# A change to a kernel

A Trainium2 kernel in Tile for eight cores. Each change is traced through the code before it is run; then its result is given, and at the end why.

## The reference

~~~python
import math
import jax, jax.numpy as jnp
from jax import lax
import numpy as np
D_MODEL = 2048
BATCH = 1
SEQ = 512
DEPTH = 1
EPS = 1e-6
MLA_HEADS = 8
QK_NOPE_DIM = 128
QK_ROPE_DIM = 64
V_HEAD_DIM = 128
QK_HEAD_DIM = QK_NOPE_DIM + QK_ROPE_DIM
Q_LORA_RANK = 512
KV_LORA_RANK = 512
MLA_WIDTH = MLA_HEADS * V_HEAD_DIM
CONV_GROUPS = 8
CONV_GROUP_DIM = 128
CONV_WIDTH = CONV_GROUPS * CONV_GROUP_DIM
MIX_WIDTH = MLA_WIDTH + CONV_WIDTH
CONV_KERNEL = 3
ROPE_THETA = 10000.0
Q_BLOCK = 128
IN_SPLITS = (Q_LORA_RANK, KV_LORA_RANK, QK_ROPE_DIM, CONV_WIDTH, CONV_WIDTH, CONV_WIDTH)
IN_WIDTH = sum(IN_SPLITS)
D_FF = 5632
kernel_name = "hymba_mla_shortconv_convffn_encoder_block"
def rmsnorm(x, g):
    xf = x.astype(jnp.float32)
    y = xf * lax.rsqrt(jnp.mean(xf * xf, axis=-1, keepdims=True) + EPS)
    return (y * g.astype(jnp.float32)).astype(x.dtype)
def conv3_centred(h, w):
    hp = jnp.pad(h, ((0, 0), (1, 1), (0, 0)))
    return hp[:, :-2] * w[0] + hp[:, 1:-1] * w[1] + hp[:, 2:] * w[2]
def rope_tables(seq, dim, dtype):
    pos = jnp.arange(seq, dtype=jnp.float32)
    inv_freq = 1.0 / (ROPE_THETA ** (jnp.arange(0, dim, 2, dtype=jnp.float32) / dim))
    ang = pos[:, None] * inv_freq[None, :]
    return jnp.cos(ang).astype(dtype), jnp.sin(ang).astype(dtype)
def apply_rope(x, cos, sin):
    half = x.shape[-1] // 2
    x1, x2 = x[..., :half], x[..., half:]
    c = cos[None, :, None, :]
    s = sin[None, :, None, :]
    return jnp.concatenate([x1 * c - x2 * s, x1 * s + x2 * c], axis=-1)
def dense_bidirectional_attention(q, k, v):
    b, s, h, dqk = q.shape
    dv = v.shape[-1]
    nb = s // Q_BLOCK
    scale = 1.0 / math.sqrt(dqk)
    qb = q.reshape(b, nb, Q_BLOCK, h, dqk).transpose(1, 0, 2, 3, 4)
    def one_block(q_blk):
        scores = jnp.einsum('bqhd,bkhd->bhqk', q_blk, k).astype(jnp.float32) * scale
        probs = jax.nn.softmax(scores, axis=-1).astype(v.dtype)
        return jnp.einsum('bhqk,bkhd->bqhd', probs, v)
    out = lax.map(one_block, qb)
    return out.transpose(1, 0, 2, 3, 4).reshape(b, s, h, dv)
def setup_float32(seed: int = 0) -> dict:
    key = jax.random.key(0)
    ks = jax.random.split(key, 20)
    f32 = jnp.float32
    def w(k, shape, fan_in):
        return jax.random.normal(k, shape, f32) * (fan_in ** -0.5)
    def gain(k, shape):
        return 1.0 + 0.02 * jax.random.normal(k, shape, f32)
    L = DEPTH
    return {
        "x": jax.random.normal(ks[0], (BATCH, SEQ, D_MODEL), f32),
        "attn_norm_g": gain(ks[1], (L, D_MODEL)),
        "w_in": w(ks[2], (L, D_MODEL, IN_WIDTH), D_MODEL),
        "q_a_norm_g": gain(ks[3], (L, Q_LORA_RANK)),
        "kv_a_norm_g": gain(ks[4], (L, KV_LORA_RANK)),
        "w_q_b": w(ks[5], (L, Q_LORA_RANK, MLA_HEADS * QK_HEAD_DIM), Q_LORA_RANK),
        "w_kv_b": w(ks[6], (L, KV_LORA_RANK, MLA_HEADS * (QK_NOPE_DIM + V_HEAD_DIM)), KV_LORA_RANK),
        "sc_conv_w": w(ks[7], (L, CONV_KERNEL, CONV_WIDTH), CONV_KERNEL),
        "out_norm_attn_g": gain(ks[8], (L, MLA_WIDTH)),
        "out_norm_conv_g": gain(ks[9], (L, CONV_WIDTH)),
        "w_o": w(ks[10], (L, MIX_WIDTH, D_MODEL), MIX_WIDTH),
        "ffn_norm_g": gain(ks[11], (L, D_MODEL)),
        "w_ffn_up": w(ks[12], (L, D_MODEL, 2 * D_FF), D_MODEL),
        "ffn_conv_w": w(ks[13], (L, CONV_KERNEL, 2 * D_FF), CONV_KERNEL),
        "ffn_conv_b": 0.01 * jax.random.normal(ks[14], (L, 2 * D_FF), f32),
        "w_ffn_down": w(ks[15], (L, D_FF, D_MODEL), D_FF),
        "final_norm_g": gain(ks[16], (D_MODEL,)),
    }
def reference_float32(x, attn_norm_g, w_in, q_a_norm_g, kv_a_norm_g, w_q_b, w_kv_b,
              sc_conv_w, out_norm_attn_g, out_norm_conv_g, w_o, ffn_norm_g,
              w_ffn_up, ffn_conv_w, ffn_conv_b, w_ffn_down, final_norm_g):
    b, s, _ = x.shape
    cos, sin = rope_tables(s, QK_ROPE_DIM, x.dtype)
    split_points = list(np.cumsum(IN_SPLITS)[:-1])
    for l in range(DEPTH):
        h = rmsnorm(x, attn_norm_g[l])
        z = h @ w_in[l]
        c_q, c_kv, k_rope, gate_b, gate_c, sc_h = jnp.split(z, split_points, axis=-1)
        q = (rmsnorm(c_q, q_a_norm_g[l]) @ w_q_b[l]).reshape(b, s, MLA_HEADS, QK_HEAD_DIM)
        q = jnp.concatenate([q[..., :QK_NOPE_DIM], apply_rope(q[..., QK_NOPE_DIM:], cos, sin)], axis=-1)
        kv = (rmsnorm(c_kv, kv_a_norm_g[l]) @ w_kv_b[l]).reshape(b, s, MLA_HEADS, QK_NOPE_DIM + V_HEAD_DIM)
        k_nope, v = kv[..., :QK_NOPE_DIM], kv[..., QK_NOPE_DIM:]
        k_pe = apply_rope(k_rope[:, :, None, :], cos, sin)
        k = jnp.concatenate([k_nope, jnp.broadcast_to(k_pe, (b, s, MLA_HEADS, QK_ROPE_DIM))], axis=-1)
        attn = dense_bidirectional_attention(q, k, v).reshape(b, s, MLA_WIDTH)
        y_conv = gate_b * conv3_centred(gate_c * sc_h, sc_conv_w[l])
        merged = jnp.concatenate([rmsnorm(attn, out_norm_attn_g[l]),
                                  rmsnorm(y_conv, out_norm_conv_g[l])], axis=-1)
        x = x + merged @ w_o[l]
        h = rmsnorm(x, ffn_norm_g[l])
        u = conv3_centred(h @ w_ffn_up[l], ffn_conv_w[l]) + ffn_conv_b[l]
        g, val = u[..., :D_FF], u[..., D_FF:]
        x = x + (jax.nn.silu(g) * val) @ w_ffn_down[l]
    return rmsnorm(x, final_norm_g)
_first_inputs = setup_float32
def setup_float32(seed=0):
    import zlib
    import numpy as np
    out = dict(_first_inputs(seed))
    spreads = {}
    factors = {'q_a_norm_g': 5.785,
     'kv_a_norm_g': 3.702,
     'out_norm_attn_g': 5.523,
     'out_norm_conv_g': 5.283,
     'ffn_norm_g': 5.075,
     'ffn_conv_b': 8.0,
     'final_norm_g': 2.907}
    for name, (base, spread) in spreads.items():
        noise = np.random.default_rng([zlib.crc32(name.encode()), seed]).standard_normal(out[name].shape)
        drawn = base * np.exp(spread * noise) if base else spread * noise
        out[name] = __import__('jax').numpy.asarray(drawn.astype(out[name].dtype))
    for name, factor in factors.items():
        out[name] = (out[name] * factor).astype(out[name].dtype)
    return out
_narrow_inputs = setup_float32
def setup_float32(seed=0):
    out = dict(_narrow_inputs(seed))
    wider = {'out_norm_attn_g': 3.41, 'out_norm_conv_g': 3.41, 'ffn_conv_b': 3.01, 'final_norm_g': 3.26}
    for name, times in wider.items():
        mean = out[name].mean()
        out[name] = (mean + times * (out[name] - mean)).astype(out[name].dtype)
    return out
_drawn_inputs = setup_float32
def setup_float32(seed=0):
    import zlib
    import numpy as np
    out = dict(_drawn_inputs(seed))
    spreads = {}
    factors = {}
    for name, (base, spread) in spreads.items():
        noise = np.random.default_rng([zlib.crc32(name.encode()), seed]).standard_normal(out[name].shape)
        drawn = base * np.exp(spread * noise) if base else spread * noise
        out[name] = __import__('jax').numpy.asarray(drawn.astype(out[name].dtype))
    for name, factor in factors.items():
        out[name] = (out[name] * factor).astype(out[name].dtype)
    return out
def setup_inputs():
    return {k: jnp.asarray(v).astype(jnp.bfloat16) for k, v in setup_float32(0).items()}
def reference(**inputs):
    out = reference_float32(**{k: v.astype(jnp.float32) for k, v in inputs.items()})
    return jax.tree.map(lambda v: v.astype(jnp.bfloat16), out)
~~~

## The kernel

This version passes the check below. Parts that the changes do not touch are left out, as marked.

~~~python
import math
import ml_dtypes
import numpy as np
from concourse import bass, mybir
BF = mybir.dt.bfloat16
F32 = mybir.dt.float32
HF = mybir.dt.float16
ACTF = mybir.ActivationFunctionType
OP = mybir.AluOpType
AX = mybir.AxisListType
PE = mybir.EngineType.PE
SP = mybir.EngineType.SP
EPS = 1e-6
S8 = ("core_a", "core_b", "hbm")
GROUPS = [list(range(8))]
NT = 4
def input_shard_spec():
    return {
# ... lines 19 to 21 left out
        "sc_conv_w": (None, None, S8),
        "out_norm_attn_g": (None, S8),
        "out_norm_conv_g": (None, S8),
        "w_o": (None, None, S8),
        "ffn_norm_g": (None, S8),
# ... lines 27 to 29 left out
def _tables():
    pos = np.arange(512, dtype=np.float32)
    inv = (1.0 / (10000.0 ** (np.arange(0, 64, 2, dtype=np.float32) / 64))).astype(np.float32)
    ang = pos[None, :] * inv[:, None]
    cos, sin = np.cos(ang), np.sin(ang)
    rope = np.concatenate([cos, cos, -sin, sin], axis=0)
    eye = np.eye(128, dtype=np.float32)
# ... lines 37 to 41 left out
def kernel(tc, ins, outs):
    nc = tc.nc
    out = outs[0]
    V, A, G, T = nc.vector, nc.scalar, nc.gpsimd, nc.tensor
    x = ins["x"]
    w_in = ins["w_in"]
    def dep(later, earlier):
        tc.add_manual_dep(
            later.ins,
            earlier.ins.name,
            mybir.DependencyInfo(mybir.DependencyClass.Sync, mybir.DependencyReason.DATA),
            reason="load order",
        )
    from contextlib import ExitStack
    with ExitStack() as es:
        cp = es.enter_context(tc.sbuf_pool(name="cp", bufs=1))
        ps = es.enter_context(tc.psum_pool(name="ps", bufs=1))
        es.enter_context(tc.manual_schedule(engines={PE, SP, mybir.EngineType.Activation, mybir.EngineType.DVE, mybir.EngineType.Pool}))
        def acc(name, dt=F32, n=512):
            return ps.tile([128, n], dt, name=name, tag="acc", bufs=6)
        def small(name, shape, dt=F32):
            return ps.tile(shape, dt, name=name, tag="small", bufs=2)
        tabb = cp.tile([128, 256], BF, name="tabb")
        eye = tabb[:, 0:128]
        dup = tabb[:, 128:256]
        ropet = cp.tile([128, 512], HF, name="ropet")
# ... lines 68 to 75 stand in the diff
        vec = cp.tile([128, 7], F32, name="vec")
        lvec = cp.tile([128, 8], F32, name="lvec")
        uvec = cp.tile([128, 48], F32, name="uvec")
        wo = cp.tile([128, 16, 256], BF, name="wo")
        UC = (256, 448)
        ug = [cp.tile([128, 16, c], BF, name=f"ug{i}") for i, c in enumerate(UC)]
        uv = [cp.tile([128, 16, c], BF, name=f"uv{i}") for i, c in enumerate(UC)]
# ... lines 83 to 89 stand in the diff
        q1 = p1.__enter__()
        xT = [q1.tile([128, 8, 256], BF, name=f"xT{i}") for i in range(4)]
        rC = q1.tile([128, 8, 66], BF, name="rC")
        xra = q1.tile([64, 8, 256], BF, name="xra")
        xr = q1.tile([128, NT, 256], BF, name="xr")
        xo2 = q1.tile([64, 2048], BF, name="xo2")
        wg = [q1.tile([128, 16, 128], BF, name=f"wg{i}") for i in range(2)]
        wq = q1.tile([128, 4, 256], BF, name="wq")
        wkv = q1.tile([128, 4, 256], BF, name="wkv")
        payx = [q1.tile([128, 256], BF, name=f"payx{i}") for i in range(4)]
# ... lines 100 to 116 stand in the diff
        csq = q1.tile([128, 512], BF, name="csq", tag="csq")
        qa_ = q1
        xo = qa_.tile([128, 1024], BF, name="xo", tag="xo")
        wc = qa_.tile([128, 16, 128], BF, name="wc", tag="wc")
        wkr = qa_.tile([128, 16, 128], BF, name="wkr", tag="wkr")
        sqj = qa_.tile([128, 1024], BF, name="sqj", tag="sqj")
        tab_np, rope_np = _tables()
# ... lines 124 to 131 stand in the diff
            return w_in[0, k0 * 128:k1 * 128, bass.ds(spid * 128 + off, 128)].rearrange("(k p) c -> p k c", p=128)
# ... lines 133 to 142 stand in the diff
            nc.sync.dma_start(out=urow[3 * h:3 * h + 3, :], in_=cw[h, :, bass.ds(spid * 704, 704)])
        nc.sync.dma_start(out=urow[6:8, :], in_=cb[:, bass.ds(spid * 704, 704)])
        V.memset(onesb[:], 1.0)
# ... lines 146 to 160 stand in the diff
        P2 = "R p f -> S p R f"
        def rsqrt(dst, src):
            G.tensor_tensor(dst, src, mhalf[0:src.shape[0], 0:src.shape[-1]], OP.pow)
        def bc(name, r, dst, pool):
            hl = pool.tile([128, 2 * NT], BF, name=f"hl_{name}")
            hilo(hl[:], r, NT)
            for t in range(NT):
                for s in range(2):
                    T.matmul(dst[:, t * 128:(t + 1) * 128], hl[:, s * NT + t:s * NT + t + 1].to_broadcast([128, 128]), eye,
                             start=(s == 0), stop=(s == 1))
        pg = small("pg", [128, 16], BF)
        T.transpose(pg[:], garow[:], eye[0:16, 0:16])
        V.tensor_copy(ga[:], pg[:])
        for i in range(4):
            pt = acc(f"pt{i}", BF, 256)
            for b in range(2):
# ... lines 177 to 197 stand in the diff
        warm(4)
        mse = q1.tile([128, 1], F32, name="mse")
        V.tensor_copy(mse[:], pss[:])
        rxo = q1.tile([128, 1], F32, name="rxo")
        rsqrt(rxo[:], mse[:])
        V.tensor_copy(payc[:, 64:65], rxo[:])
        V.tensor_copy(payc[:, 65:66], rxo[:])
        prx = small("prx", [128, 64])
        T.matmul(prx[:], payc[0:64, 64:65].to_broadcast([64, 128]), eye[0:64, 0:64], start=True, stop=True)
        lastx = V.tensor_copy(payc[:, 0:64], prx[:])
        bcast(c1, 0, rC, payc, P2)
        d = nc.sync.dma_start(out=wkv[:], in_=ins["w_kv_b"][0].rearrange("(k p) c -> p k c", p=128))
        dep(d, lastx)
        nc.sync.dma_start(out=ropet[:], in_=rope_d[:, :])
        rxb = rC[:, :, 0:64]
        pl = small("pl", [128, 8], BF)
        T.transpose(pl[:], lrow[:], eye[0:8, 0:8])
        V.tensor_copy(lvec[:], pl[:])
        G.tensor_copy(gcol[:], lvec[:, bass.ds(gpid, 1)])
        goa, goc, gf = vec[:, 0:1], vec[:, 1:2], vec[:, 2:4]
# ... lines 218 to 237 stand in the diff
            lastc = V.scalar_tensor_tensor(
                pay1[:, hs].rearrange("p (r t) -> p r t", r=4), pc[h][:].rearrange("p (r t) -> p r t", r=4), gcol[:],
                rxb[:, 4 * h:4 * h + 4, :], OP.mult, OP.mult)
            bcast(c1, (1, 15)[h], r1[:, :, hs], pay1[:, hs], P2)
            A.activation(csq[:, hs], pc[h][:], ACTF.Square)
        d = nc.sync.dma_start(out=wkr[:, :, 0:64], in_=w_in[0, :, 1024:1088].rearrange("(k p) c -> p k c", p=128))
        dep(d, lastc)
# ... lines 245 to 254 stand in the diff
        nc.sync.dma_start(out=xo2[:], in_=x[0, :, :])
        nc.sync.dma_start(out=wg[0][:, 0:8, :], in_=win(1088 + 1024, 0, 8))
        pv = small("pv", [128, 7], BF)
        T.transpose(pv[:], vrow[:], eye[0:7, 0:7])
        V.tensor_copy(vec[:], pv[:])
        pz = {}
        def conv_mm(i, n0=0, n1=16):
            if i not in pz:
                pz[i] = acc(f"pz{i}")
            for n in range(n0, n1):
                k = n
                T.matmul(pz[i][:], wg[i][:, k, :], xk(k), start=(n == 0), stop=(n == 15))
        qb = q1
        qn = qb.tile([128, 512], HF, name="qn", tag="qn")
        qa = qb.tile([128, 512], HF, name="qa")
        kn = qb.tile([128, 512], HF, name="kn")
        vv = qb.tile([128, NT, 128], BF, name="vv")
        ssq = qb.tile([128, 2, NT], F32, name="ssq")
        ssq8 = ssq[:].rearrange("p a b -> p (a b)")
        rqk = qb.tile([128, 2, NT], F32, name="rqk")
        rqs = qb.tile([128, NT], F32, name="rqs")
# ... lines 276 to 278 left out
        for h in range(2):
            hs = slice(256 * h, 256 * h + 256)
            for k in range(4):
                T.matmul(pkn[:, hs], wkv[:, k, 0:128], r1[:, 4 + k, hs], start=(k == 0), stop=(k == 3))
            for t in (2 * h, 2 * h + 1):
                for k in range(4):
                    T.matmul(pvv[:, t * 128:(t + 1) * 128], r1[:, 4 + k, t * 128:(t + 1) * 128], wkv[:, k, 128:256],
                             start=(k == 0), stop=(k == 3))
        G.tensor_copy(ropeo[:], ropet[:, bass.ds(gpid * 64, 64)])
        V.tensor_tensor(roperx[:], ropeo[:], payc[:, 0:64], OP.mult)
        def q_stat(i):
            sumr(ssq[:, i, :], rs[:, 4 * i:4 * i + 4, :], NT)
            rsqrt(rqk[:, i, :], ssq[:, i, :])
        q_stat(1)
        V.tensor_copy(wkr[:, :, 64:96], wkr[:, :, 32:64])
        V.tensor_copy(wkr[:, :, 96:128], wkr[:, :, 0:32])
# ... lines 295 to 301 stand in the diff
        kro = q1.tile([128, 64], HF, name="kro")
        V.tensor_tensor(kro[:], pk[:], roperx[:], OP.mult)
        pk2 = small("pk2", [128, 64])
        T.matmul(pk2[:], dup, kro[:], start=True, stop=True)
        lastk = V.tensor_copy(payk[:], pk2[:])
        bcast(c1, 3, rk, payk, P2)
        q_stat(0)
        rkvb = qb.tile([128, 512], F32, name="rkvb", tag="rkvb")
        A.copy(rkvb[:], prkv[:])
        pqn = acc("pqn")
        for k in range(4):
            T.matmul(pqn[:], wq[:, k, 0:128], r1[:, k, :], start=(k == 0), stop=(k == 3))
        A.copy(qn[:], pqn[:])
        V.tensor_copy(wq[:, :, 192:224], wq[:, :, 160:192])
        V.tensor_copy(wq[:, :, 224:256], wq[:, :, 128:160])
        V.tensor_tensor(kn[:], pkn[:], rkvb[:], OP.mult)
# ... lines 318 to 320 left out
        V.tensor_scalar(rqs[:], rqk[:, 0, :], 1.0 / math.sqrt(192.0), None, OP.mult)
        for h in range(2):
            hs = slice(256 * h, 256 * h + 256)
            V.tensor_tensor(qa[:, hs], pqa[:, hs], rope[:, hs], OP.mult)
        for t in range(NT):
            A.activation(vv[:, t, :], pvv[:, t * 128:(t + 1) * 128], ACTF.Copy, scale=rkv[:, t:t + 1])
        G.tensor_tensor(rx2[:].rearrange("p (r t) -> p r t", r=8), rxb, rxb, OP.mult)
        inc = c1.remote_dma_broadcast_einops(xra[:], xo2[:], remote_sem=c1.sems[12], rearrange="R p (S c) -> S p R c")
        c1.wait_inc(c1.sems[12], inc, acquire=[xra[:]])
        w_up = ins["w_ffn_up"]
        def wup(base, c0, n):
            return w_up[0, :, bass.ds(spid * 704 + base + c0, n)].rearrange("(k p) c -> p k c", p=128)
        d = nc.sync.dma_start(out=wg[0][:, 8:16, :], in_=win(1088 + 1024, 8, 16))
        dep(d, lastk)
        nc.sync.dma_start(out=wg[1][:], in_=win(1088 + 2048))
        wg.append(q1.tile([128, 16, 128], BF, name="wg2", tag="wc"))
        nc.sync.dma_start(out=wg[2][:], in_=win(1088))
        nc.sync.dma_start(out=wo[:], in_=ins["w_o"][0].rearrange("(k p) c -> p k c", p=128))
        nc.sync.dma_start(out=ug[0][:], in_=wup(0, 0, 256))
        mx = qb.tile([128, NT], F32, name="mx")
        nb = qb.tile([128, NT], F32, name="nb")
        sm = qb.tile([128, NT], F32, name="sm")
        ri = qb.tile([128, NT], F32, name="ri")
        pr = [qb.tile([128, 512], BF, name=f"pr{t}") for t in range(NT)]
        pT = qb.tile([128, NT, 512], BF, name="pT", tag="wkr")
        def soft_a(t):
            ss = acc(f"ss{t}")
            c = slice(t * 128, (t + 1) * 128)
            T.matmul(ss[:], qn[:, c], kn[:], start=True, stop=False)
            T.matmul(ss[:], qa[:, c], rk[:].rearrange("p r c -> p (r c)"), start=False, stop=True)
            V.tensor_reduce(mx[:, t:t + 1], ss[:], AX.X, OP.max)
            V.scalar_tensor_tensor(nb[:, t:t + 1], mx[:, t:t + 1], -1.0, rqs[:, t:t + 1], OP.mult, OP.mult)
            A.activation(pr[t][:], ss[:], ACTF.Exp, bias=nb[:, t:t + 1], scale=rqs[:, t:t + 1],
                         accum_out=sm[:, t:t + 1])
        def soft_b(t):
            V.reciprocal(ri[:, t:t + 1], sm[:, t:t + 1])
            V.tensor_scalar(pr[t][:], pr[t][:], ri[:, t:t + 1], None, OP.mult)
# ... lines 358 to 366 left out
        zs0 = qb.tile([128, 512], F32, name="zs0", tag="rkvb")
        tp = qb.tile([128, 514], BF, name="tp")
        cu = qb.tile([128, 512], F32, name="cu")
        osq = qb.tile([128, 512], BF, name="osq")
        def pv_t(t):
            pp = acc("pp", BF, 512)
            for k in range(NT):
                T.transpose(pp[:, k * 128:(k + 1) * 128], pr[t][:, k * 128:(k + 1) * 128], eye)
            A.copy(pT[:, :, t * 128:(t + 1) * 128], pp[:].rearrange("p (k c) -> p k c", k=NT))
        def pv_a(h):
            po = acc("po", F32, 256)
            hs = slice(h * 256, (h + 1) * 256)
            for k in range(NT):
                T.matmul(po[:], vv[:, k, :], pT[:, k, hs], start=(k == 0), stop=(k == NT - 1))
            A.activation(osq[:, hs], po[:], ACTF.Square, scale=1024 ** -0.5)
            V.tensor_scalar(payo[h][:, 0:256], po[:], goa, None, OP.mult)
        def pv_b(h):
            pos = small("pos", [128, 2])
# ... lines 385 to 391 stand in the diff
        V.tensor_tensor(zs0[:], pz[0][:], rx2[:], OP.mult)
        pv_t(0)
        pv_t(1)
        conv_mm(1, 0, 4)
        pv_a(0)
        pv_t(2)
        pv_t(3)
        conv_mm(1, 4, 8)
        lasto = pv_b(0)
        pv_a(1)
        conv_mm(1, 8, 12)
        pv_b(1)
        conv_mm(1, 12, 16)
        V.memset(tp[:, 0:1], 0.0)
        V.memset(tp[:, 513:514], 0.0)
        V.tensor_tensor(tp[:, 1:513], pz[1][:], zs0[:], OP.mult)
        for h in range(2):
            c0 = 256 * h
            A.mul(cu[:, c0:c0 + 256], tp[:, 1 + c0:257 + c0], scw[:, 1:2])
        def conv_cu(h):
            c0 = 256 * h
# ... lines 413 to 420 stand in the diff
            for n in range(n0, n1):
                k = n
                T.matmul(pz2[h][:], wg[2][:, k, :], xk(k)[:, 4 * h:4 * h + 4, :], start=(n == 0), stop=(n == 15))
        gate_b(0)
        for hh in range(2):
            G.tensor_copy(xr[64 * hh:64 * hh + 64, :, :], xra[:, hh:8:2, :])
        yv = qb.tile([128, 512], BF, name="yv", tag="csq")
        ysq = qb.tile([128, 512], BF, name="ysq", tag="qn")
        def y_a(h):
            hs = slice(h * 256, (h + 1) * 256)
            V.tensor_tensor(yv[:, hs], pz2[h][:], cu[:, hs], OP.mult)
            A.activation(ysq[:, hs], yv[:, hs], ACTF.Square, scale=1024 ** -0.5)
            V.tensor_scalar(payy[h][:, 0:256], yv[:, hs], goc, None, OP.mult)
        def y_b(h):
            pys = small("pys", [128, 2])
# ... lines 436 to 460 stand in the diff
            for k in range(8):
                T.matmul(pat[t][:], ro[h][:, k, j * 128:(j + 1) * 128], wo[:, k, :], start=(k == 0), stop=(k == 7))
        def attn_ev(t):
            V.scalar_tensor_tensor(xc[:, t, :], pat[t][:], ra[:, t:t + 1], xr[:, t, :], OP.mult, OP.add)
        def conv_mm2(t):
            h, j = divmod(t, 2)
            pcv[t] = acc(f"pcv{t}", F32, 256)
            for k in range(8):
# ... lines 469 to 475 stand in the diff
        p2 = {}
        def x2_tr(t):
            p2[t] = acc(f"p2{t}", BF, 256)
# ... lines 479 to 487 stand in the diff
        def x2_fp(t):
            V.scalar_tensor_tensor(x2[:, t, :], pcv[t][:], rc[:, t:t + 1], xc[:, t, :], OP.mult, OP.add)
        w_dn = ins["w_ffn_down"]
        def load_wd(j):
            return nc.sync.dma_start(
                out=wd[:, j, :, :],
# ... lines 494 to 506 stand in the diff
        T.transpose(pu[:, 40:48], urow[:, 576:704], eye[0:8, 0:8])
        V.tensor_copy(uvec[:], pu[:])
        pm = small("pm", [64, 8], BF)
        T.transpose(pm[:], urow[:, 640:704], eye[0:8, 0:8])
        um = cp.tile([128, 4], F32, name="um")
        V.tensor_copy(um[0:64, 0:3], pm[:, 0:3])
# ... lines 513 to 535 stand in the diff
        conv_mm2(2)
        conv_ev2(2)
        conv_mm2(3)
        x2_tr(2)
        conv_ev2(3)
        last2 = x2_send(2)
        x2_fp(2)
        x2_fp(3)
        r2 = cp.tile([128, NT], F32, name="r2")
        r2hl = cp.tile([128, 8], BF, name="r2hl")
        pr2 = acc("pr2")
# ... lines 547 to 553 stand in the diff
            for j in range(2):
                t = 2 * h + j
                for s in range(2):
                    c = 4 * h + 2 * s + j
                    T.matmul(pr2[:, t * 128:(t + 1) * 128], r2hl[:, c:c + 1].to_broadcast([128, 128]), eye,
                             start=(s == 0), stop=(s == 1))
            A.copy(r2b[:, h * 256:(h + 1) * 256], pr2[:, h * 256:(h + 1) * 256])
        pus = {}
        def up_mm(j, gate, halves=(0, 1), ks=range(16)):
            if (j, gate) not in pus:
                pus[(j, gate)] = acc(f"pu{j}{int(gate)}")
            pu_ = pus[(j, gate)]
            if j < 5:
                w = (ug if gate else uv)[0 if j < 2 else 1]
                c0 = (j if j < 2 else j - 2) * 128
            else:
                w, c0 = wmix, 0
            for h in halves:
                for k in ks:
                    T.matmul(pu_[:, h * 256:(h + 1) * 256], w[:, k, c0:c0 + 128], r3[h][:, k // 2, :, (k % 2) * 128:(k % 2) * 128 + 128],
# ... lines 574 to 576 left out
        x2_tr(3)
        last3 = x2_send(3)
        up_mm(0, True, (0,), range(8, 16))
        d = nc.sync.dma_start(out=uv[0][:], in_=wup(5632, 0, 256))
        dep(d, last3)
        nc.sync.dma_start(out=ug[1][:], in_=wup(0, 256, 448))
        nc.sync.dma_start(out=uv[1][:], in_=wup(5632, 256, 448))
        for j in range(5):
            load_wd(j)
        for half in range(2):
            nc.sync.dma_start(
                out=wdh[64 * half:64 * half + 64, :, :],
                in_=w_dn[0].rearrange("(m h q) c -> h q m c", h=2, q=704)[half, 640:704])
        nc.sync.dma_start(out=gfin[:], in_=ins["final_norm_g"][:].unsqueeze(0).to_broadcast([128, 256]))
        r2_stat(0)
        r2_stat(1)
        cc.close()
        p1.__exit__(None, None, None)
# ... lines 595 to 606 stand in the diff
            V.memset(prs[i][:, 513:514], 0.0)
        cnt = [0]
        wmix = q2.tile([128, 16, 128], BF, name="wmix")
        def up_ew(pu_, w0, w1, w2, bb, name):
            p = prs[cnt[0] % 3]
            cnt[0] += 1
            u = q2.tile([128, 512], F32, name=f"u_{name}", tag="u", bufs=4)
            V.tensor_tensor(p[:, 1:513], pu_[:], r2b[:], OP.mult)
            A.activation(u[:], p[:, 1:513], ACTF.Identity, scale=w1, bias=bb)
            V.scalar_tensor_tensor(u[:], p[:, 0:512], w0, u[:], OP.mult, OP.add)
            V.scalar_tensor_tensor(u[:], p[:, 2:514], w2, u[:], OP.mult, OP.add)
            return u
        def silu(dst, src):
            A.activation(dst, src, ACTF.Silu)
# ... lines 621 to 623 left out
        def gate_ew(j):
            u = up_ew(pus[(j, True)], *taps(j, 0), f"g{j}")
            s = q2.tile([128, 512], BF, name=f"sg{j}", tag="sg", bufs=3)
            silu(s[:], u[:])
            sg[j] = s
        def val_ew(j):
            u = up_ew(pus[(j, False)], *taps(j, 1), f"v{j}")
            V.tensor_tensor(av[j][:], u[:], sg[j][:], OP.mult)
            bcast(c2, j, ar[j], av[j], P2)
# ... lines 633 to 646 left out
            gate_ew(j)
        for j in (2, 3):
            up_mm(j, False)
            val_ew(j)
        up_mm(5, True)
        u = up_ew(pus[(5, True)], um[:, 0:1], um[:, 1:2], um[:, 2:3], um[:, 3:4], "m")
        s = q2.tile([128, 512], BF, name="sg5", tag="sg", bufs=3)
        silu(s[64:128, :], u[0:64, :])
        V.tensor_tensor(av[5][64:128, :], u[64:128, :], s[64:128, :], OP.mult)
        inc = c2.remote_dma_broadcast_einops(ar[5][64:128], av[5][64:128], remote_sem=c2.sems[5], repeat=P2)
        c2.wait_inc(c2.sems[5], inc, acquire=[ar[5][64:128]])
        up_mm(4, True)
        gate_ew(4)
# ... lines 660 to 667 stand in the diff
            t, c0, n = parts[i]
            ts = slice(t * 128, t * 128 + 128)
            nr = 8 if j < 5 else 4
            for r in range(nr):
                if j < 5:
                    lhs, rhs = ar[j][:, r, ts], wd[:, j, r, c0:c0 + n]
                else:
                    lhs, rhs = ar[5][:, 2 * r + 1, ts], wdh[:, r, c0:c0 + n]
                T.matmul(pd[i][:], lhs, rhs, start=i not in started, stop=last and r == nr - 1, skip_group_check=True)
                started.add(i)
# ... lines 678 to 711 stand in the diff
        for i in range(LAST + 2):
# ... lines 713 to 720 stand in the diff
~~~

## The check

Each version is built for the chip and then run in the instruction-level simulator with its race detector on. The run must end, and the outputs must be finite and agree with the reference within bounds. A version can fail by a data race, a semaphore race, a deadlock, NaN or inf, wrong values, a read of memory that it has not written, or a refusal by the build. The simulator fills memory that was never written with NaN and refuses most reads of bytes that still belong to an earlier tile. Tile gives a tile its slot at its first write; tiles of one tag take their slots in the order in which the code first writes them, while other ready work may be reordered; a deadlock over slots is found when the kernel is built.

## Change 1, to the kernel above

~~~diff
--- before.py
+++ after.py
@@ -68,8 +68,7 @@
         rope = ropet[:]
         onesb = cp.tile([128, 128], BF, name="onesb")
         mhalf = cp.tile([128, 8], F32, name="mhalf")
-        garow = cp.tile([16, 128], BF, name="garow")
-        vrow = cp.tile([7, 128], BF, name="vrow")
+        garow = cp.tile([16, 128], BF, name="garow", tag="garow")
         lrow = cp.tile([8, 128], BF, name="lrow")
         urow = cp.tile([8, 704], BF, name="urow")
         ga = cp.tile([128, 16], F32, name="ga")
@@ -83,7 +82,7 @@
         wd = cp.tile([128, 5, 8, 256], BF, name="wd")
         wdh = cp.tile([128, 4, 256], BF, name="wdh")
         gfin = cp.tile([128, 256], BF, name="gfin")
-        r3 = [cp.tile([128, 8, 2, 258], BF, name=f"r3{h}") for h in range(2)]
+        r3 = [cp.tile([128, 8, 2, 260], BF, name=f"r3{h}") for h in range(2)]
         x2 = cp.tile([128, NT, 256], F32, name="x2")
         r2b = cp.tile([128, 512], F32, name="r2b")
         p1 = tc.sbuf_pool(name="p1", bufs=1)
@@ -100,17 +99,18 @@
         payc = q1.tile([128, 66], BF, name="payc")
         pay1 = q1.tile([128, 512], HF, name="pay1")
         r1 = q1.tile([128, 8, 512], HF, name="r1")
-        pays = q1.tile([128, 8], BF, name="pays")
-        rs = q1.tile([128, 8, 8], BF, name="rs")
+        pays = q1.tile([128, 16], BF, name="pays")
+        rs = q1.tile([128, 8, 16], BF, name="rs")
         payk = q1.tile([128, 64], HF, name="payk")
         rk = q1.tile([128, 8, 64], HF, name="rk")
-        payy = [q1.tile([128, 260], BF, name=f"payy{h}") for h in range(2)]
-        ry = [q1.tile([128, 8, 260], BF, name=f"ry{h}") for h in range(2)]
-        payo = [q1.tile([128, 260], BF, name=f"payo{h}") for h in range(2)]
-        ro = [q1.tile([128, 8, 260], BF, name=f"ro{h}") for h in range(2)]
-        pay3 = [q1.tile([128, 258], BF, name=f"pay3{t}") for t in range(NT)]
+        payy = [q1.tile([128, 264], BF, name=f"payy{h}") for h in range(2)]
+        ry = [q1.tile([128, 8, 264], BF, name=f"ry{h}") for h in range(2)]
+        payo = [q1.tile([128, 264], BF, name=f"payo{h}") for h in range(2)]
+        ro = [q1.tile([128, 8, 264], BF, name=f"ro{h}") for h in range(2)]
+        pay3 = [q1.tile([128, 260], BF, name=f"pay3{t}") for t in range(NT)]
         rx2 = q1.tile([128, 512], F32, name="rx2")
         rx4 = q1.tile([128, NT], F32, name="rx4")
+        rx4s = q1.tile([128, NT], F32, name="rx4s")
         gcol = q1.tile([128, 1], F32, name="gcol")
         ropeo = q1.tile([128, 64], F32, name="ropeo")
         roperx = q1.tile([128, 64], F32, name="roperx")
@@ -124,8 +124,8 @@
         tab_d = nc.inline_tensor(tab_np, name="tabs")
         rope_d = nc.inline_tensor(rope_np, name="ropes")
         spid = nc.sync.partition_id()
+        A.dma_start(out=xo[:], in_=x[0].rearrange("t (h c) -> h t c", h=2))
         A.dma_start(out=tabb[:], in_=tab_d[:, :])
-        A.dma_start(out=xo[:], in_=x[0].rearrange("t (h c) -> h t c", h=2))
         A.dma_start(out=garow[:], in_=ins["attn_norm_g"][0].rearrange("(k p) -> k p", p=128))
         gpid = nc.gpsimd.partition_id()
         def win(off, k0=0, k1=16):
@@ -133,10 +133,6 @@
         nc.sync.dma_start(out=wc[:], in_=win(0))
         A.dma_start(out=lrow[0:4, :], in_=ins["q_a_norm_g"][0].rearrange("(k p) -> k p", p=128))
         A.dma_start(out=lrow[4:8, :], in_=ins["kv_a_norm_g"][0].rearrange("(k p) -> k p", p=128))
-        nc.sync.dma_start(out=vrow[0:1, :], in_=ins["out_norm_attn_g"][:, :])
-        nc.sync.dma_start(out=vrow[1:2, :], in_=ins["out_norm_conv_g"][:, :])
-        nc.sync.dma_start(out=vrow[2:4, :], in_=ins["ffn_norm_g"][0].rearrange("(k p) -> k p", p=128))
-        nc.sync.dma_start(out=vrow[4:7, :], in_=ins["sc_conv_w"][0])
         cw = ins["ffn_conv_w"][0].rearrange("t (h c) -> h t c", h=2)
         cb = ins["ffn_conv_b"][0].rearrange("(h c) -> h c", h=2)
         for h in range(2):
@@ -146,15 +142,24 @@
         V.memset(mhalf[:], -0.5)
         shared = xT + [rC, r1, rs, rk, ry[0], ry[1], ro[0], ro[1], r3[0], r3[1], xra]
         cc = es.enter_context(ExitStack())
-        c1 = cc.enter_context(tc.collective(replica_groups=GROUPS, shared_outs=[b[:] for b in shared], sems=18))
-        def hilo(dst, src, n, parts=0):
-            eps = EPS / parts if parts else 0.0
+        c1 = cc.enter_context(tc.collective(replica_groups=GROUPS, shared_outs=[b[:] for b in shared], sems=19))
+        def hilo(dst, src, n, eps=0.0):
             V.tensor_scalar(dst[:, 0:n], src, eps, None, OP.add)
             return V.scalar_tensor_tensor(dst[:, n:2 * n], src, eps, dst[:, 0:n], OP.add, OP.subtract)
+        def words(pay, c0, n, senders):
+            w = pay[:, c0:c0 + 4 * n].bitcast(F32)
+            V.memset(w[:, n:2 * n], EPS / senders)
+            return w[:, 0:n]
+        wy = [words(payy[h], 256, 2, 8) for h in range(2)]
+        wo_ = [words(payo[h], 256, 2, 8) for h in range(2)]
+        ws = words(pays, 0, 4, 4)
+        w3 = [words(pay3[t], 256, 1, 8) for t in range(NT)]
         def sumr(dst, rcv, n):
-            V.tensor_reduce(dst, rcv.rearrange("p r (s t) -> p t r s", s=2), AX.XY, OP.add)
+            V.tensor_reduce(dst, rcv.bitcast(F32).rearrange("p r (s t) -> p t r s", s=2), AX.XY, OP.add)
         def bcast(coll, i, dst, src, pat):
             dst, src = dst[:], src[:]
+            if src.dtype == BF:
+                dst, src = dst.bitcast(F32), src.bitcast(F32)
             inc = coll.remote_dma_broadcast_einops(dst, src, remote_sem=coll.sems[i], repeat=pat)
             coll.wait_inc(coll.sems[i], inc, acquire=[dst])
             return coll.last_trigger
@@ -177,21 +182,31 @@
                 kk = i * 2 + b
                 T.transpose(pt[:, b * 128:(b + 1) * 128], xo[:, kk * 128:(kk + 1) * 128], eye)
             V.tensor_tensor(
-                payx[i][:].rearrange("p (h b t) -> p b h t", h=2, b=2),
+                payx[i][:].rearrange("p (b h t) -> p b h t", h=2, b=2),
                 pt[:].rearrange("p (b h t) -> p b h t", b=2, h=2),
                 ga[:].rearrange("p (h b) -> p b h", h=2)[:, i * 2:i * 2 + 2, :].unsqueeze(3).to_broadcast([128, 2, 2, 64]),
                 OP.mult,
             )
-            bcast(c1, (10, 11, 13, 14)[i], xT[i], payx[i], P2)
+            if i < 3:
+                bcast(c1, (10, 11, 13)[i], xT[i], payx[i], P2)
+            else:
+                for b in range(2):
+                    bs = slice(b * 128, b * 128 + 128)
+                    bcast(c1, (14, 18)[b], xT[i][:, :, bs], payx[i][:, bs], P2)
         def warm(n):
             pw = small("pw", [128, 256])
             for i in range(n):
                 T.matmul(pw[:], eye, tabb[:], start=True, stop=True, skip_group_check=True)
+        vrow = cp.tile([7, 128], BF, name="vrow", tag="garow")
+        nc.sync.dma_start(out=vrow[0:1, :], in_=ins["out_norm_attn_g"][:, :])
+        nc.sync.dma_start(out=vrow[1:2, :], in_=ins["out_norm_conv_g"][:, :])
+        nc.sync.dma_start(out=vrow[2:4, :], in_=ins["ffn_norm_g"][0].rearrange("(k p) -> k p", p=128))
+        nc.sync.dma_start(out=vrow[4:7, :], in_=ins["sc_conv_w"][0])
         warm(10)
         ssx = q1.tile([128, 1], F32, name="ssx")
         A.activation(sqj[:], xo[:], ACTF.Square, scale=2048 ** -0.5, accum_out=ssx[:])
         sxh = q1.tile([128, 2], BF, name="sxh")
-        hilo(sxh[:], ssx[:], 1, 2)
+        hilo(sxh[:], ssx[:], 1, EPS / 2)
         pss = small("pss", [128, 1])
         for s in range(2):
             T.matmul(pss[:], dup, sxh[:, s:s + 1], start=(s == 0), stop=(s == 1))
@@ -218,20 +233,21 @@
         scw = vec[:, 4:7]
         def xk(k):
             h, b = divmod(k, 8)
-            c0 = (h * 2 + b % 2) * 64
+            c0 = (b % 2 * 2 + h) * 64
             return xT[b // 2][:, :, c0:c0 + 64]
-        KORD = [0, 1, 8, 9, 2, 3, 10, 11, 4, 5, 12, 13, 6, 7, 14, 15]
+        KORD = [0, 1, 8, 9, 2, 3, 10, 11, 4, 5, 12, 13, 6, 14, 7, 15]
         for hh in range(2):
             V.tensor_copy(rx4[64 * hh:64 * hh + 64, :], rC[64 * hh:64 * hh + 64, hh:8:2, 64])
+        V.tensor_tensor(rx4s[:], rx4[:], rx4[:], OP.mult)
         pc = [acc(f"pc{h}", F32, 256) for h in range(2)]
         def c_mm(n, h):
             k = KORD[n]
             T.matmul(pc[h][:], wc[:, k, :], xk(k)[:, 4 * h:4 * h + 4, :], start=(n == 0), stop=(n == 15))
-        for n in range(12):
+        for n in range(14):
             for h in range(2):
                 c_mm(n, h)
         for h in range(2):
-            for n in range(12, 16):
+            for n in range(14, 16):
                 c_mm(n, h)
         for h in range(2):
             hs = slice(256 * h, 256 * h + 256)
@@ -245,10 +261,7 @@
         pcs = small("pcs", [128, NT])
         for t in range(NT):
             T.matmul(pcs[:, t:t + 1], csq[:, t * 128:(t + 1) * 128], onesb[:, 0:1], start=True, stop=True)
-        scs = q1.tile([128, NT], F32, name="scs")
-        V.scalar_tensor_tensor(scs[:], pcs[:], 1.0 / 512, rx4[:], OP.mult, OP.mult)
-        V.tensor_tensor(scs[:], scs[:], rx4[:], OP.mult)
-        lasts = hilo(pays[:], scs[:], NT, 4)
+        lasts = V.scalar_tensor_tensor(ws, pcs[:], 1.0 / 512, rx4s[:], OP.mult, OP.mult)
         bcast(c1, 2, rs, pays, P2)
         d = nc.sync.dma_start(out=wq[:, :, 0:192], in_=ins["w_q_b"][0].rearrange("(k p) c -> p k c", p=128))
         dep(d, lasts)
@@ -295,7 +308,7 @@
         pk = small("pk", [128, 64])
         for k in range(16):
             h, b = divmod(k, 8)
-            c0 = (h * 2 + b % 2) * 64
+            c0 = (b % 2 * 2 + h) * 64
             T.matmul(pk[:], wkr[:, k, :], payx[b // 2][:, c0:c0 + 64], start=(k == 0), stop=(k == 15))
         prkv = acc("prkv")
         bc("rkv", rkv, prkv, qb)
@@ -385,7 +398,7 @@
             for j in range(2):
                 t = 2 * h + j
                 T.matmul(pos[:, j:j + 1], osq[:, t * 128:(t + 1) * 128], onesb[:, 0:1], start=True, stop=True)
-            last = hilo(payo[h][:, 256:260], pos[:], 2, 8)
+            last = V.tensor_copy(wo_[h], pos[:])
             bcast(c1, 4 + h, ro[h], payo[h], P2)
             return last
         conv_mm(0, 3, 16)
@@ -413,8 +426,6 @@
             cuh = cu[:, c0:c0 + 256]
             V.scalar_tensor_tensor(cuh, tp[:, c0:c0 + 256], scw[:, 0:1], cuh, OP.mult, OP.add)
             V.scalar_tensor_tensor(cuh, tp[:, 2 + c0:258 + c0], scw[:, 2:3], cuh, OP.mult, OP.add)
-            cu3 = cuh.rearrange("p (r t) -> p r t", r=4)
-            V.tensor_tensor(cu3, cu3, rxb[:, 4 * h:4 * h + 4, :], OP.mult)
         conv_cu(0)
         pz2 = [acc(f"pz2{h}", F32, 256) for h in range(2)]
         def gate_b(h, n0=0, n1=16):
@@ -436,25 +447,24 @@
             for j in range(2):
                 t = 2 * h + j
                 T.matmul(pys[:, j:j + 1], ysq[:, t * 128:(t + 1) * 128], onesb[:, 0:1], start=True, stop=True)
-            last = hilo(payy[h][:, 256:260], pys[:], 2, 8)
+            last = V.tensor_tensor(wy[h], pys[:], rx4s[:, 2 * h:2 * h + 2], OP.mult)
             bcast(c1, 6 + h, ry[h], payy[h], P2)
             return last
         ra = qb.tile([128, NT], F32, name="ra")
         rc = qb.tile([128, NT], F32, name="rc")
         def stat(dst, sums_ap, tag):
-            nn = sums_ap.shape[2] // 2
+            nn = sums_ap.shape[2] // 4
             tmp = qb.tile([128, nn], F32, name=f"st_{tag}")
             sumr(tmp[:], sums_ap, nn)
             rsqrt(dst, tmp[:])
         xc = qb.tile([128, NT, 256], F32, name="xc")
         x2h = qb.tile([128, NT, 256], BF, name="x2h", tag="sqj")
-        ss2 = qb.tile([128, NT], F32, name="ss2")
-        sj2 = qb.tile([128, 256], BF, name="sj2")
         pat, pcv = {}, {}
         def attn_stat(h):
-            stat(ra[:, 2 * h:2 * h + 2], ro[h][:, :, 256:260], f"ra{h}")
+            stat(ra[:, 2 * h:2 * h + 2], ro[h][:, :, 256:264], f"ra{h}")
         def conv_stat(h):
-            stat(rc[:, 2 * h:2 * h + 2], ry[h][:, :, 256:260], f"rc{h}")
+            stat(rc[:, 2 * h:2 * h + 2], ry[h][:, :, 256:264], f"rc{h}")
+            V.tensor_tensor(rc[:, 2 * h:2 * h + 2], rc[:, 2 * h:2 * h + 2], rx4[:, 2 * h:2 * h + 2], OP.mult)
         def attn_mm(t):
             h, j = divmod(t, 2)
             pat[t] = acc(f"pat{t}", F32, 256)
@@ -469,7 +479,7 @@
                 T.matmul(pcv[t][:], ry[h][:, k, j * 128:(j + 1) * 128], wo[:, 8 + k, :], start=(k == 0), stop=(k == 7))
         def conv_ev2(t):
             V.scalar_tensor_tensor(x2h[:, t, :], pcv[t][:], rc[:, t:t + 1], xc[:, t, :], OP.mult, OP.add)
-            A.activation(sj2[:], x2h[:, t, :], ACTF.Square, scale=2048 ** -0.5, accum_out=ss2[:, t:t + 1])
+            return A.activation(yv[:, 0:256], x2h[:, t, :], ACTF.Square, scale=2048 ** -0.5, accum_out=w3[t])
         def conv_wo(t):
             conv_mm2(t)
             conv_ev2(t)
@@ -479,9 +489,8 @@
             for f in range(2):
                 T.transpose(p2[t][:, f * 128:f * 128 + 128], x2h[:, t, f * 128:(f + 1) * 128], eye)
         def x2_send(t):
-            V.tensor_tensor(pay3[t][:, 0:256].rearrange("p (f c) -> p f c", f=2), p2[t][:].rearrange("p (f c) -> p f c", f=2),
+            last = V.tensor_tensor(pay3[t][:, 0:256].rearrange("p (f c) -> p f c", f=2), p2[t][:].rearrange("p (f c) -> p f c", f=2),
                             gf.unsqueeze(2).to_broadcast([128, 2, 128]), OP.mult)
-            last = hilo(pay3[t][:, 256:258], ss2[:, t:t + 1], 1, 8)
             h, j = divmod(t, 2)
             bcast(c1, (8, 9, 16, 17)[t], r3[h][:, :, j, :], pay3[t], P2)
             return last
@@ -494,13 +503,29 @@
                 in_=w_dn[0].rearrange("(r q) c -> q r c", q=704)[j * 128:(j + 1) * 128])
         y_a(0)
         conv_cu(1)
-        gate_b(1, 0, 10)
+        gate_b(1)
         y_b(0)
-        gate_b(1, 10, 16)
         y_a(1)
         attn_stat(0)
         attn_mm(0)
         y_b(1)
+        attn_stat(1)
+        attn_mm(1)
+        attn_ev(0)
+        attn_ev(1)
+        conv_mm2(0)
+        conv_stat(0)
+        conv_ev2(0)
+        conv_mm2(1)
+        x2_tr(0)
+        conv_ev2(1)
+        x2_send(0)
+        attn_mm(2)
+        x2_tr(1)
+        x2_send(1)
+        conv_stat(1)
+        x2_fp(0)
+        x2_fp(1)
         pu = small("pu", [128, 48], BF)
         for j in range(5):
             T.transpose(pu[:, 8 * j:8 * j + 8], urow[:, j * 128:(j + 1) * 128], eye[0:8, 0:8])
@@ -513,23 +538,6 @@
         V.tensor_copy(um[0:64, 3:4], pm[:, 6:7])
         V.tensor_copy(um[64:128, 0:3], uvec[64:128, 43:46])
         V.tensor_copy(um[64:128, 3:4], uvec[64:128, 47:48])
-        attn_stat(1)
-        attn_mm(1)
-        attn_ev(0)
-        attn_ev(1)
-        conv_mm2(0)
-        conv_stat(0)
-        conv_ev2(0)
-        conv_mm2(1)
-        x2_tr(0)
-        conv_ev2(1)
-        x2_send(0)
-        x2_fp(0)
-        attn_mm(2)
-        x2_tr(1)
-        conv_stat(1)
-        x2_send(1)
-        x2_fp(1)
         attn_ev(2)
         attn_mm(3)
         attn_ev(3)
@@ -547,7 +555,7 @@
         def r2_stat(h):
             h2 = slice(2 * h, 2 * h + 2)
             tmp = cp.tile([128, 2], F32, name=f"st_r2{h}")
-            V.tensor_reduce(tmp[:], r3[h][:, :, :, 256:258].rearrange("p r j s -> p j r s"), AX.XY, OP.add)
+            V.tensor_reduce(tmp[:], r3[h][:, :, :, 256:260].bitcast(F32).rearrange("p r j s -> p j r s"), AX.XY, OP.add)
             rsqrt(r2[:, h2], tmp[:])
             hilo(r2hl[:, 4 * h:4 * h + 4], r2[:, h2], 2)
         def r2_bc(h):
@@ -595,12 +603,16 @@
         q2 = es.enter_context(tc.sbuf_pool(name="p2", bufs=1, reuse_waits="tile"))
         ar = [q2.tile([128, 8, 512], BF, name=f"ar{j}") for j in range(6)]
         r4 = [q2.tile([128, 8, 260], BF, name=f"r4{t}") for t in range(NT - 1)]
-        r4 += [q2.tile([128, 8, 128], BF, name="r43"), q2.tile([128, 8, 132], BF, name="r44")]
+        r4 += [q2.tile([128, 8, 192], BF, name="r43"), q2.tile([128, 8, 70], BF, name="r44")]
         av = [q2.tile([128, 512], BF, name=f"av{j}") for j in range(6)]
         pay4 = [q2.tile([128, 260], BF, name=f"pay4{t}") for t in range(NT - 1)]
-        pay4 += [q2.tile([128, 128], BF, name="pay43"), q2.tile([128, 132], BF, name="pay44")]
-        c2 = es.enter_context(tc.collective(
-            replica_groups=GROUPS, shared_outs=[b[:] for b in ar + r4], sems=11))
+        pay4 += [q2.tile([128, 192], BF, name="pay43"), q2.tile([128, 70], BF, name="pay44")]
+        w4 = [words(pay4[t], 256, 1, 8) for t in range(NT - 1)]
+        w44 = pay4[4][:, 64:70].bitcast(F32)
+        V.memset(w44[:, 2:3], EPS / 8)
+        w4 += [w44[:, 0:1], w44[:, 1:2]]
+        cc2 = es.enter_context(ExitStack())
+        c2 = cc2.enter_context(tc.collective(replica_groups=GROUPS, shared_outs=[b[:] for b in ar], sems=6))
         prs = [q2.tile([128, 514], BF, name=f"prs{i}") for i in range(3)]
         for i in range(3):
             V.memset(prs[i][:, 0:1], 0.0)
@@ -660,8 +672,10 @@
         up_mm(4, False)
         val_ew(4)
         G.tensor_copy(ar[5][0:64, 1:8:2, :], ar[5][64:128, 0:8:2, :])
+        cc2.close()
+        c3 = es.enter_context(tc.collective(replica_groups=GROUPS, shared_outs=[b[:] for b in r4], sems=5))
         LAST = NT - 1
-        parts = [(t, 0, 256) for t in range(LAST)] + [(LAST, 0, 128), (LAST, 128, 128)]
+        parts = [(t, 0, 256) for t in range(LAST)] + [(LAST, 0, 192), (LAST, 192, 64)]
         pd = [acc(f"pd{i}", F32, n) for i, (_, _, n) in enumerate(parts)]
         started = set()
         def dn_j(i, j, last=False):
@@ -678,34 +692,32 @@
         def finish(t):
             st = q2.tile([128, 1], F32, name=f"fs{t}")
             if t < LAST:
-                sumr(st[:], r4[t][:, :, 256:258], 1)
+                sumr(st[:], r4[t][:, :, 256:260], 1)
             else:
-                V.tensor_reduce(st[:], r4[4][:, :, 128:132], AX.XY, OP.add)
+                V.tensor_reduce(st[:], r4[4][:, :, 64:70].bitcast(F32), AX.XY, OP.add)
             rf = q2.tile([128, 1], F32, name=f"rf{t}")
             rsqrt(rf[:], st[:])
             ot = q2.tile([128, 8, 256], BF, name=f"ot{t}", tag="ot", bufs=2)
             if t < LAST:
                 V.tensor_scalar(ot[:], r4[t][:, :, 0:256], rf[:], None, OP.mult)
             else:
-                A.mul(ot[:, 0:4, 0:128], r4[3][:, 0:4, :], rf[:])
-                V.tensor_scalar(ot[:, 4:8, 0:128], r4[3][:, 4:8, :], rf[:], None, OP.mult)
-                V.tensor_scalar(ot[:, :, 128:256], r4[4][:, :, 0:128], rf[:], None, OP.mult)
-            nc.sync.dma_start(out=out[0, t * 128:(t + 1) * 128, :], in_=ot[:].rearrange("p r c -> p (r c)"))
-        s34 = q2.tile([128, 2], F32, name="s34")
+                A.mul(ot[:, :, 192:256], r4[4][:, :, 0:64], rf[:])
+                V.tensor_scalar(ot[:, :, 0:192], r4[3][:], rf[:], None, OP.mult)
+            return ot
+        def store(t, ot):
+            return nc.sync.dma_start(out=out[0, t * 128:(t + 1) * 128, :], in_=ot[:].rearrange("p r c -> p (r c)"))
         def tail(i):
             t, c0, n = parts[i]
             x3 = q2.tile([128, 256], F32, name=f"x3{i}", tag="x3", bufs=2)
             V.tensor_tensor(x3[:, 0:n], pd[i][:], x2[:, t, c0:c0 + n], OP.add)
             s3 = q2.tile([128, 256], BF, name=f"s3{i}", tag="s3", bufs=2)
-            s4 = q2.tile([128, 1], F32, name=f"s4{i}")[:] if i < LAST else s34[:, i - LAST:i - LAST + 1]
-            A.activation(s3[:, 0:n], x3[:, 0:n], ACTF.Square, scale=2048 ** -0.5, accum_out=s4)
-            V.tensor_tensor(pay4[i][:, 0:n], x3[:, 0:n], gfin[:, c0:c0 + n], OP.mult)
-            if i < LAST:
-                hilo(pay4[i][:, n:n + 2], s4, 1, 8)
-                V.memset(pay4[i][:, n + 2:n + 4], 0.0)
-            elif i > LAST:
-                hilo(pay4[i][:, n:n + 4], s34[:], 2, 16)
-            bcast(c2, 6 + i, r4[i], pay4[i], P2)
+            if i <= LAST:
+                A.activation(s3[:, 0:n], x3[:, 0:n], ACTF.Square, scale=2048 ** -0.5, accum_out=w4[i])
+            else:
+                V.scalar_tensor_tensor(s3[:, 0:n], x3[:, 0:n], 1.0 / 2048, x3[:, 0:n], OP.mult, OP.mult, accum_out=w4[i])
+            last = V.tensor_tensor(pay4[i][:, 0:n], x3[:, 0:n], gfin[:, c0:c0 + n], OP.mult)
+            bcast(c3, i, r4[i], pay4[i], P2)
+            return last
         for j in (0, 1):
             for i in range(LAST):
                 dn_j(i, j)
@@ -713,8 +725,10 @@
             for j in (0, 1, 2, 3, 5, 4):
                 if j > 1 or i >= LAST:
                     dn_j(i, j, j == 4)
-            tail(i)
+            lastp = tail(i)
             if 0 < i < LAST:
-                finish(i - 1)
-        finish(LAST - 1)
-        finish(LAST)
+                store(i - 1, finish(i - 1))
+            elif i == LAST:
+                held = finish(LAST - 1)
+        dep(store(LAST - 1, held), lastp)
+        store(LAST, finish(LAST))
~~~

### Trace

1. Hunks in diff order.
 - `vrow` moves into `garow`'s tag.
 - `r3` rows go 258→260, `rs`/`pays` 8→16, `payy/ry/payo/ro` 260→264, `pay3` 258→260. `rx4s` is new.
 - The `xo` load goes ahead of `tabb`, and the four `vrow` loads move later on SP.
 - c1 gets 19 sems. `hilo` takes eps directly. `words` is new. `sumr` and `bcast` bitcast to F32.
 - `payx` columns become `(b h t)`, and `xT[3]` is sent in two halves. `xk`, `KORD` and the `pk` offsets follow.
 - `scs` is gone. `wo_`, `wy`, `w3` and `ws` replace hi/lo pairs. The rx factor leaves `cu`, and `conv_stat` multiplies by `rx4`.
 - The x2 section is reordered around `pu`/`pm`.
 - `r4`/`pay4` split 192/64. c2 has 6 sems and closes early, and c3 has 5. `finish`, `store` and `tail` are reshaped.

2. `garow`/`vrow`. `T.transpose(pg[:], garow[:], ...)` is the only printed reader of `garow`, and it stands before the new `vrow` loads. Could SP wait on itself? That transpose needs `garow` and `tabb`, both loaded from the A queue. The SP loads behind `vrow` (`wkv`, `ropet`) are not needed by it. `T.transpose(pv[:], vrow[:], ...)` comes later. No cycle, and the order of first writes is garow, vrow.

3. `words`. For `payy` c0=256, n=2: columns 256..264 are 4 words. Words 2..3 get EPS/8, and words 0..1 are returned. Byte offset 512 is 4-aligned. For `pays` n=4: 8 words, with 4..7 = EPS/4. For `pay3` n=1: 2 words. Every payload word is therefore written once its sum is written.
 - `sumr` on `rs[:, 4i:4i+4, :]` views [128,4,8] words, s=2, t=4, and adds four sums plus 4·EPS/4.
 - `stat` has `nn = 8 // 4 = 2`, with 8·EPS/8.
 - `r2_stat` views [128,8,2,2] as p j r s, giving [128,2].
 - `hilo` for `sxh` keeps EPS/2; `bc` and `r2_stat` take 0 as before.

4. Bitcast in `bcast`. Row lengths in BF elements are payx 256, half slices 128, payc 66, pays 16, 264, 260, av 512, pay4 260/192/70. All are even. Row strides are even too (r3: 520 and 260). HF payloads `pay1` and `payk` skip the branch. Could a pair of bf16 values read as F32 be NaN? Its top half is a bf16 value, so only if that value was NaN already. The move is a DMA with equal dtypes on both sides, so no cast arises.

5. x layout. `pt` column is b*128+h*64+t, and `payx` is now the same. For k=9: h=1, b=1, c0=(1*2+1)*64=192, which is b=1, h=1 of `xT[0]`. Correct. For k=14: h=1, b=6, c0=64 in `xT[3]`, inside the first half. For k=7: b=7, c0=128, second half. `KORD` holds 0..15 once each. Position 13 is k=14, so `range(14)` needs only half 0 of `xT[3]`, and 7 and 15 come last. The `pk` loop reads `payx` with the same formula. Sems 14 and 18 are distinct, and the used indices 0..18 fit 19.

6. Low-rank statistic. Before: pcs/512·rx4·rx4. Now `ws` = pcs/512·`rx4s`, with `V.tensor_tensor(rx4s[:], rx4[:], rx4[:], OP.mult)` written earlier on V. One PSUM input. Same value.

7. Conv branch. `zs0 = pz0*rx2` and `tp = pz1*zs0` hold both rx factors of gate_c·sc_h; the one for gate_b was in `cu` and is gone, so the true y is rx·yv. `wy[h] = pys * rx4s[:, 2h:2h+2]` restores rx² in the mean square. `rc` is then multiplied by `rx4`, token on partition, column t, so pcv·rc restores rx. Is any reader of `rc` served before the product? `conv_ev2(0)` follows `conv_stat(0)`, and `conv_ev2(2)` follows `conv_stat(1)`. The values agree.

8. `conv_ev2` now writes its squares into `yv[:, 0:256]`. Does anything still need `yv`? `y_a(1)` reads it on A and V before any `conv_ev2` in the code; `pys` uses `ysq`. Tile orders A's write after V's read. The accumulator lands in `w3[t]`, F32, before `x2_send(t)` broadcasts `pay3[t]`: for t=0, `conv_ev2(0)` then `x2_send(0)`; for t=3, `conv_ev2(3)` then `x2_send(3)`. Written before sent.

9. PSUM slots. Acc tiles from pz2, in the order of their first writes: pz20, pz21, pat0, pat1, pcv0, pcv1, p20, pat2, p21, pat3, pcv2, pcv3.
 - p20 needs pz20, freed by `y_a(0)`. p21 needs pat0, freed by `attn_ev(0)`.
 - Even if pcv2 had to wait for pcv0, whose last reader `x2_fp(0)` moved later, that reader still stands on V before `attn_ev(2)`.
 - Is there a cycle? `x2_fp(0)` waits on V behind `x2_send(1)`, which waits for `x2_tr(1)` on T. That stands before `conv_mm2(2)`. It also stands behind `conv_stat(1)`, which needs `ry[1]`, sent after `y_b(1)`.
 - `pu` and `pm` need small slots left by the two `pys`, read by V earlier.
 All arrows point backwards.

10. `gate_b(1)` whole before `y_b(0)`: T only runs sixteen matmuls before `pys`. `pz21` has its own tile, so nothing is held.

11. c2 to c3. c2 uses indices 0..5 of 6 and c3 uses 0..4 of 5. `cc2.close()` comes after every c2 broadcast and wait in the text, and `ar` is still read by `dn_j` afterwards, each covered by its `wait_inc(..., acquire=[dst])`. Could a fast core write a slow core's `r4` or reused sems? The collective sends ready signals that peers wait for, so c3 sends to a core follow its opening of c3. How close treats the semaphores is the builder's affair and not printed. No printed line shows an unordered increment.

12. Tail. parts 3 and 4 are (3,0,192) and (3,192,64). `pay4[4]` has 70 columns: 64 data plus 3 words at byte 128. Word 0 is written by A in `tail(3)`, word 1 by V in `tail(4)`, word 2 by memset EPS/8, all before broadcast 4. `pay4[3]` is 192 data columns, fully written. `V.scalar_tensor_tensor(... accum_out=w4[i])` sums x3·x3/2048 into F32. The Trainium skill allows a DVE op an accumulator output, but does not say whether this builder call takes the argument; that is a small open risk. Its two SBUF inputs are the same tile, so same quadrant.

13. `finish(3)` sums 8×3 words, total eps EPS. A writes 192:256 from `r4[4]`, V writes 0:192 from `r4[3]`; all of `ot` is covered. Stores: i=1 stores 0, i=2 stores 1, i=3 holds 2, and after the loop 2 and 3. With two `ot` slots, ot2 waits for store 0 and ot3 for store 1, both issued before. Does `dep(store(LAST-1, held), lastp)` cycle? `lastp` is V's product in `tail(4)`, which stands after `finish(2)` and does not need store 2. `finish(2)` needs peers' `tail(2)` and, for the slot of ot2, store 0, which is issued before. No cycle.

14. Space. q1 drops `sj2` (512 B), `scs` and `ss2`, and gains about 256+128+64 B. `cp` gains 128 and loses 256. `r4` changes by +1024−992. Growth is negligible.

15. No fault is found. The riskiest new access is the read of `r4[4]`'s three words, closed by `V.memset(w44[:, 2:3], EPS / 8)` and the two `accum_out` writes before the broadcast. What remains open is the builder's handling of that V accumulator argument and of a third collective. The forecast is that the version passes.

Verdict before the run: it passes the check (chance of passing: 86 in 100).

### Result

The version passed the check.

## Why change 1 passed

A near version produced NaN or inf:

~~~text
concourse.bass_interp.WorkerFailure: Worker process crashed during simulation: 1 (exit code 1), 3 (exit code 1), 4 (exit code 1), 5 (exit code 1), 6 (exit code 1), 7 (exit code 1), 8 (exit code 1)
Worker 1 raised bass_rust.NonfiniteError: pays_147 has 2 nan elements, 0.09765625%
(The other workers' errors are in this exception's `raised`, and on stderr.)
~~~

From that version to this one:

~~~diff
--- before.py
+++ after.py
@@ -159,4 +159,6 @@
         def bcast(coll, i, dst, src, pat):
             dst, src = dst[:], src[:]
+            if src.dtype == BF:
+                dst, src = dst.bitcast(F32), src.bitcast(F32)
             inc = coll.remote_dma_broadcast_einops(dst, src, remote_sem=coll.sems[i], repeat=pat)
             coll.wait_inc(coll.sems[i], inc, acquire=[dst])
~~~

The place where the near version broke is the four sums that `ws` puts into `pays`. `words` makes an F32 view of a BF tile: `w = pay[:, c0:c0 + 4 * n].bitcast(F32)`. With n=4 the 16 BF columns become 8 words, four sums and four of EPS/4. Each sum then fills two BF columns, and the lower column is an arbitrary 16-bit pattern of the F32 mantissa. Read as bf16, such a pattern can be NaN although the F32 word is finite.

The version passes because `bcast` turns both sides back: `if src.dtype == BF:` followed by `dst, src = dst.bitcast(F32), src.bitcast(F32)`. The broadcast then reads whole F32 words.

The near version differs only by lacking those two lines, so it sent `pays[:]` as BF. Its message is `pays_147 has 2 nan elements, 0.09765625%`. That share is 2 of 2048, and 128 × 16 columns is 2048, so the simulator counted `pays` in BF elements, which fits low halves seen as bf16. The message names no instruction, but in the printed code only the broadcast reads `pays`, and the two missing lines change nothing but the views of the broadcasts in `bcast`. The rule, that a read is checked for NaN in its operand's dtype, comes from the message and the code.

The trace in hindsight. Steps 3 and 4 decide it, but step 4 never named the real danger: low mantissa halves of the F32 sums read as bf16. It asked only the reverse question, whether bf16 pairs read as F32 are NaN. Its answer there, only if the top value was NaN already, misses that an infinite top half over a nonzero lower half is NaN as well; with finite payloads this does no harm.

Step 14 holds. Per row 128→192 and 132→70 give, over 8 rows of 2 bytes, +1024 and −992 for `r4`. In `cp`, `r3` gains 2 tiles × 16 × 2 × 2 bytes, 128 in all, and `vrow` no longer takes its own 256 bytes. In q1 the widened tiles and `rx4s` come to 464 bytes, close to the step's "about 256+128+64 B".

Step 8 names `y_a(1)` as the reader of `yv`, but the columns 0:256 that `conv_ev2` overwrites are read in `y_a(0)`, which stands earlier still, so its conclusion is unharmed.

Step 11 rested on unseen closing code. The pass settles the V accumulator argument and the third collective in the simulator.

To carry over. When F32 values are packed into a BF tile through a bitcast, check that each later operand covering those bytes, the broadcast's included, is viewed as F32, because the simulator judges NaN in the operand's dtype.
